# A change to a kernel

A Trainium2 kernel in Tile. Each change is traced through the code before it is run; then its result is given, and at the end why.

## The inputs

From the reference program:

~~~python
D_MODEL = 1024
BATCH = 1
SEQ = 1024
DEPTH = 2
CTX_LEN = 256
GRID_W = 64
EPS = 1e-6
N_MOD = 6
N_MIXERS = 4
GROUP_WIDTH = D_MODEL // N_MIXERS
MIX_WIDTH = N_MIXERS * GROUP_WIDTH
SSD_HEAD_DIM = 64
SSD_HEADS = GROUP_WIDTH // SSD_HEAD_DIM
SSD_GROUPS = 2
SSD_STATE = 128
SSD_CONV = 4
SSD_CHUNK = 128
SSD_CONV_CH = GROUP_WIDTH + 2 * SSD_GROUPS * SSD_STATE
SSD_IN = GROUP_WIDTH + SSD_CONV_CH + 2 * SSD_HEADS
LRU_WIDTH = GROUP_WIDTH
LRU_BLOCKS = 4
LRU_BLOCK_W = LRU_WIDTH // LRU_BLOCKS
LRU_CONV = 4
LRU_C = 8.0
LRU_IN = 2 * LRU_WIDTH
ATTN_HEAD_DIM = 64
ATTN_Q_HEADS = GROUP_WIDTH // ATTN_HEAD_DIM
ATTN_KV_HEADS = 2
ATTN_GQA = ATTN_Q_HEADS // ATTN_KV_HEADS
ATTN_IN = (ATTN_Q_HEADS + 2 * ATTN_KV_HEADS) * ATTN_HEAD_DIM
Q_BLOCK = 128
WINDOW = 128
ROPE_THETA = 10000.0
ROPE_AXIS_DIM = ATTN_HEAD_DIM // 2
IN_COLS = SSD_IN + LRU_IN + 2 * ATTN_IN
IN_SPLITS = (SSD_IN, SSD_IN + LRU_IN, SSD_IN + LRU_IN + ATTN_IN)
FFN_HIDDEN = 4 * D_MODEL
F32 = jnp.float32
~~~

The reference program's inputs, by name, type and shape:

~~~text
x: float32 [1, 1024, 1024]
c: float32 [1, 1024]
ctx: float32 [1, 256, 1024]
c_ctx: float32 [1024]
w_mod: float32 [2, 1024, 6144]
b_mod: float32 [2, 6144]
g_mix: float32 [2, 1024]
w_in: float32 [2, 1024, 2568]
ssd_conv_w: float32 [2, 4, 768]
ssd_conv_b: float32 [2, 768]
ssd_a_log: float32 [2, 2, 4]
ssd_dt_bias: float32 [2, 2, 4]
ssd_d: float32 [2, 4]
ssd_norm_g: float32 [2, 256]
lru_conv_w: float32 [2, 4, 256]
lru_conv_b: float32 [2, 256]
lru_lambda: float32 [2, 2, 256]
lru_w_a: float32 [2, 2, 4, 64, 64]
lru_b_a: float32 [2, 2, 256]
lru_w_i: float32 [2, 2, 4, 64, 64]
lru_b_i: float32 [2, 2, 256]
gqa_q_norm: float32 [2, 64]
gqa_k_norm: float32 [2, 64]
swa_q_norm: float32 [2, 64]
swa_k_norm: float32 [2, 64]
swa_sink: float32 [2, 4]
w_out: float32 [2, 1024, 1024]
g_ffn: float32 [2, 1024]
w_ffn1: float32 [2, 1024, 4096]
w_ffn2: float32 [2, 4096, 1024]
~~~

## The kernel

This version passes the check below. Parts that the changes do not touch are left out, as marked.

~~~python
from contextlib import ExitStack
import numpy as np
import concourse.bass as bass
from concourse import mybir
F32 = mybir.dt.float32
F32R = mybir.dt.float32r
AF = mybir.ActivationFunctionType
ALU = mybir.AluOpType
AX = mybir.AxisListType
P = 128
D = 1024
SEQ = 1024
CTX = 256
T = CTX + SEQ
KD = D // P
NT = T // P
DEPTH = 2
FFN = 4096
EPS = 1e-6
WU = 264
G_CTX = (0, 256)
G_LAT = ((256, 512), (768, 512))
G_ALL = (G_CTX,) + G_LAT
C_GMIX, C_GFFN, C_BMOD, C_SCW, C_SCB, C_SD, C_SG = 0, 8, 16, 64, 88, 94, 96
C_LCW, C_LCB, C_LAM, C_LBA, C_LBI, NPP = 98, 106, 108, 112, 116, 120
R_GC, R_GD, R_DTB, R_AL, R_SK, NRW = 0, 192, 384, 392, 400, 404
K_ID, K_ONE, K_LE, K_GE, K_WM, NCST = 0, 128, 256, 384, 512, 896
W_Z, W_X, W_B, W_C, W_DT = 0, 256, 512, 768, 1024
W_LG, W_LX, W_AC, W_AD = 1032, 1288, 1544, 2056
GELU_C = 0.7978845608028654
def f(ap):
    return ap.bitcast(F32)
class Net:
    def __init__(self, tc, ctx, I, out, dbg=None):
        self.tc, self.nc, self.I, self.out, self.dbg = tc, tc.nc, I, out, dbg or {}
        en = ctx.enter_context
        self.cp = en(tc.tile_pool(name="cp", bufs=1))
        self.up = en(tc.tile_pool(name="up", bufs=25))
        self.sp = en(tc.tile_pool(name="sp", bufs=16))
        self.wp = en(tc.tile_pool(name="wp", bufs=3))
        self.tp = en(tc.tile_pool(name="tp", bufs=6))
        self.pp = en(tc.tile_pool(name="pp", bufs=8, space=bass.MemoryType.PSUM))
        self.dp = en(tc.tile_pool(name="dp", bufs=1, space=bass.MemoryType.DRAM))
    def U(self, dt=F32):
        return self.up.tile([P, T], dt, tag="u", name="u")
    def S(self, n=512, dt=F32):
        return self.sp.tile([P, 512], dt, tag="s", name="s")[:, :n]
    def PS(self):
        return self.pp.tile([P, 512], F32, tag="ps", name="ps")
    def tiny(self, n, tag="t"):
        return self.tp.tile([P, 32], F32, tag=tag, name=tag)[:, :n]
    def const(self, shape, name, dt=F32):
        return self.cp.tile(list(shape), dt, tag=name, name=name)
    def copy_a(self, o, i, **k):
        self.nc.scalar.activation(o, i, AF.Copy, **k)
    def act(self, o, i, fn, **k):
        self.nc.scalar.activation(o, i, fn, **k)
    def stt(self, o, a, s, b, op0, op1):
        self.nc.vector.scalar_tensor_tensor(o, a, s, b, op0=op0, op1=op1)
    def mm3(self, o, ah, al, bh, bl, start, stop):
        mm = self.nc.tensor.matmul
        mm(o, ah, bh, start=start, stop=False)
        mm(o, ah, bl, start=False, stop=False)
        mm(o, al, bh, start=False, stop=stop)
    def save(self, name, ap):
        if name in self.dbg:
            self.nc.sync.dma_start(self.dbg[name], ap)
    def setup(self):
        nc = self.nc
        cst = self.const([P, NCST], "cst")
        nc.sync.dma_start(cst, self.I["cst"])
        self.ident = cst[:, K_ID:K_ID + P]
        self.ones = cst[:, K_ONE:K_ONE + P]
        self.le = cst[:, K_LE:K_LE + P]
# ... lines 75 to 88 left out
    def late_setup(self):
        nc = self.nc
        self.cos = self.const([P, 8, 64], "cos")
        nc.sync.dma_start(self.cos, self.I["cos"])
        self.sin = self.const([P, 8, 64], "sin")
        nc.sync.dma_start(self.sin, self.I["sin"])
# ... lines 95 to 97 left out
        pp = self.const([P, NPP], f"pp{l}")
# ... lines 99 to 105 left out
        sp = self.tiny(4)
# ... lines 107 to 113 left out
    def layer_rows(self, l):
        nc = self.nc
        p = self.L[l]
        rw = self.cp.tile([P, NRW], F32, tag="rw", name="rw")
        nc.sync.dma_start(rw, self.I["rw"][l:l + 1, :].to_broadcast([P, NRW]))
        ea = self.cp.tile([P, 8], F32, tag="ea", name="ea")
        self.act(ea, rw[:, R_AL:R_AL + 8], AF.Exp)
        p["rw"], p["ea"] = rw, ea
    def softplus(self, o, x, n):
        nc = self.nc
        tl = [self.tp.tile([P, 80], F32, tag="sf", name="sf", bufs=4)[:, :n] for _ in range(4)]
# ... lines 125 to 132 left out
        for c in (13.0, 11.0, 9.0, 7.0, 5.0, 3.0):
            self.stt(q, q, 1.0 / c, z, ALU.add, ALU.mult)
        self.stt(q, q, 1.0, s, ALU.add, ALU.mult)
        nc.vector.tensor_scalar(e, x, 0.0, None, op0=ALU.max)
        self.stt(o, q, 2.0, e, ALU.mult, ALU.add)
    def wsplit(self, loads, n):
        nc = self.nc
        raw = self.wp.tile([P, 4 * WU], F32, tag="raw", name="raw", bufs=2)[:, :n]
        for dst, src in loads(raw):
            nc.sync.dma_start(dst, src)
        wh = self.wp.tile([P, 4 * WU], F32R, tag="wh", name="wh")[:, :n]
        self.copy_a(wh, raw)
        wl = self.wp.tile([P, 4 * WU], F32R, tag="wl", name="wl")[:, :n]
        nc.gpsimd.tensor_sub(wl, raw, f(wh))
        return wh, wl
    def wcols(self, w, c0):
        return self.wsplit(lambda r: [(r.rearrange("p (k c) -> p k c", k=KD),
                                       w[:, c0:c0 + P].rearrange("(k p) c -> p k c", p=P))], 1024)
    def wrows(self, w, r0):
        return self.wsplit(lambda r: [(r, w[r0:r0 + P, :])], 1024)
    def mod_bank(self, l, b):
        nc = self.nc
        ps = self.PS()
        for k in range(KD):
            for hf in range(2):
                raw = self.wp.tile([P, 4 * WU], F32, tag="raw", name="raw", bufs=2)[:, :1024]
                c0 = 2048 * b + 1024 * hf
                nc.sync.dma_start(raw, self.I["w_mod"][l, k * P:(k + 1) * P, c0:c0 + 1024])
                for q in range(2):
                    cg = 2 * hf + q
                    nc.tensor.matmul(ps[32 * cg:32 * cg + 32, :], self.csil[:, k, :], raw[:, 512 * q:512 * q + 512],
                                     start=k == 0, stop=k == KD - 1, skip_group_check=True,
                                     tile_position=(0, 32 * cg))
        sb = self.S()
        self.copy_a(sb, ps)
        pt = self.PS()
        for q in range(4):
            nc.tensor.transpose(pt[:, q * P:(q + 1) * P], sb[:, q * P:(q + 1) * P], self.ident)
        m = self.L[l]["mods"]
        v = pt.rearrange("p (q c j) -> p c q j", q=4, c=4)[:, :, :, 0:2]
        bm = self.L[l]["pp"][:, C_BMOD + 16 * b:C_BMOD + 16 * b + 16].rearrange("p (c q) -> p c q", c=4)
        for st in range(2):
            nc.vector.tensor_add(m[:, 16 * b:16 * b + 16, st].rearrange("p (c q) -> p c q", c=4), v[:, :, :, st], bm)
    def mods(self, l, banks):
        nc = self.nc
        p = self.L[l]
        if "mods" not in p:
            p["mods"] = self.const([P, 48, 2], f"mods{l}")
            p["s"] = [self.const([P, 8, 2], f"ms{l}{i}") for i in range(2)]
        for b in banks:
            self.mod_bank(l, b)
            if b != 1:
                i, j, cg = (0, 1, C_GMIX) if b == 0 else (1, 4, C_GFFN)
                for st in range(2):
                    self.stt(p["s"][i][:, :, st], p["mods"][:, 8 * j:8 * j + 8, st], 1.0, p["pp"][:, cg:cg + 8],
                             ALU.add, ALU.mult)
    def load_x(self):
# ... lines 190 to 193 left out
        for t in range(NT):
            raw = self.wp.tile([P, 4 * WU], F32, tag="raw", name="raw", bufs=2)[:, :D]
            nc.sync.dma_start(raw, srcs[t])
            for hf in range(2):
                ps = self.PS()
                for q in range(4):
                    k = 4 * hf + q
# ... lines 201 to 208 left out
    def spill_x(self, xT):
        xd = []
        for k in range(KD):
            d = self.dp.tile([P, T], F32, tag=f"xd{self.nd}_{k}", name=f"xd{self.nd}_{k}")
            self.nc.sync.dma_start(d, xT[k])
            xd.append(d)
        self.nd += 1
        return xd
    nd = 0
    def unspill_x(self, xd, need_ctx):
        xT = []
        for k in range(KD):
            x = self.U()
            self.nc.sync.dma_start(x, xd[k])
            xT.append(x)
        return xT
    def norm(self, l, i, xT, groups):
        nc = self.nc
        p = self.L[l]
        hh = [self.U(F32R) for _ in range(KD)]
        hl = [self.U(F32R) for _ in range(KD)]
        for (t0, n) in groups:
            t = slice(t0, t0 + n)
            st = 1 if t0 < CTX else 0
            acc = self.S(n)
            for k in range(KD):
                if k == 0:
                    self.act(acc, xT[k][:, t], AF.Square)
                else:
                    sq = self.S(n)
                    self.act(sq, xT[k][:, t], AF.Square)
                    nc.vector.tensor_add(acc, acc, sq)
            nt = n // P
            pss = self.PS()
            for j in range(nt):
                nc.tensor.matmul(pss[:, j:j + 1], acc[:, j * P:(j + 1) * P], self.ones[:, 0:1], start=True, stop=True)
            ms = self.tiny(nt)
            nc.vector.tensor_scalar(ms, pss[:, :nt], 1.0 / D, EPS, op0=ALU.mult, op1=ALU.add)
            rs = self.tiny(nt)
            nc.gpsimd.tensor_tensor(rs, ms, self.mhalf.to_broadcast([P, nt]), op=ALU.pow)
            rb = self.PS()
            for j in range(nt):
                nc.tensor.transpose(rb[:, j * P:(j + 1) * P], rs[:, j:j + 1].to_broadcast([P, P]), self.ident)
            for k in range(KD):
                a = self.S(n)
                nc.vector.tensor_mul(a, xT[k][:, t], rb[:, :n])
                sc, sh = p["s"][i][:, k, st:st + 1], p["mods"][:, 24 * i + k, st:st + 1]
                nc.scalar.activation(hh[k][:, t], a, AF.Identity, scale=sc, bias=sh)
                nc.vector.tensor_scalar(a, a, sc, sh, op0=ALU.mult, op1=ALU.add)
                nc.gpsimd.tensor_sub(hl[k][:, t], a, f(hh[k][:, t]))
        return hh, hl
    def proj(self, w, h, groups, evac):
        hh, hl = h
        wh, wl = w
        for (t0, n) in groups:
            t = slice(t0, t0 + n)
            ps = self.PS()
            for k in range(KD):
                c = slice(k * P, k * P + P)
                self.mm3(ps[:, :n], wh[:, c], wl[:, c], hh[k][:, t], hl[k][:, t], k == 0, k == KD - 1)
            evac(ps[:, :n], t0, n)
    def conv(self, src, w, b, groups_lat_only=False):
        nc = self.nc
        o = self.U()
        segs = ((CTX, SEQ),) if groups_lat_only else ((0, CTX), (CTX, SEQ))
        for (t0, n) in segs:
            self.act(o[:, t0:t0 + n], src[:, t0:t0 + n], AF.Identity, scale=w[:, 2:3], bias=b)
            for k, s in ((0, -2), (1, -1), (3, 1)):
                a, e = t0 + max(0, -s), t0 + n - max(0, s)
                self.stt(o[:, a:e], src[:, a + s:e + s], w[:, k:k + 1], o[:, a:e], ALU.mult, ALU.add)
        return o
    def pcol(self, l, h, c0, groups):
        o = self.U()
        def ev(ps, t0, n):
            self.copy_a(o[:, t0:t0 + n], ps)
        self.proj(self.wcols(self.I["w_in"][l], c0), h, groups, ev)
        return o
    def unit_proj(self, l, h, base, kv, rope_r, with_dt):
# ... lines 287 to 292 left out
            def loads(r, kh=kh):
                r = r.rearrange("p (k c) -> p k c", k=4)
                def src(c0, n):
                    return w[512 * kh:512 * kh + 512, c0:c0 + n].rearrange("(k p) c -> p k c", p=P)
                ls = [(r[:, :, 0:128], src(base + 128 * kv, 128)),
                      (r[:, :, 128:192], src(base + 256 + 64 * kv, 64)),
                      (r[:, :, 192:256], src(base + 384 + 64 * kv, 64))]
                if with_dt:
                    ls.append((r[:, :, 256:264], src(W_DT, 8)))
                return ls
# ... lines 303 to 306 left out
        V = self.U(F32R).rearrange("p (c d) -> p c d", d=P)
        if with_dt:
            self.dtr = self.tp.tile([P, NT, 8], F32, tag="dtr", name="dtr", bufs=1)
        g = self.L[l]["rw"][:, rope_r:rope_r + 192]
        for tp in range(NT // 2):
# ... lines 312 to 344 left out
            nc.vector.tensor_mul(n1.rearrange("p (a g d) -> p a g d", a=2, d=64),
                                 qk.rearrange("p a (g d) -> p a g d", d=64),
                                 rs.rearrange("p (a g) -> p a g", a=2)[:, :, :, None].to_broadcast([P, 2, 3, 64]))
            n1v = n1.rearrange("p (a c) -> p a c", a=2)
            nc.gpsimd.tensor_mul(n1v, n1v, g[:, None, :].to_broadcast([P, 2, 192]))
            if tp > 0:
                ct = self.cos[:, 2 * tp - 2:2 * tp, :]
# ... lines 352 to 354 left out
                nc.vector.tensor_mul(n2.rearrange("p (a g d) -> p a g d", a=2, d=64), n14,
                                     ct[:, :, None, :].to_broadcast([P, 2, 3, 64]))
                n3 = self.S(384)
                for a in range(2):
# ... lines 359 to 361 left out
                    for hf in range(2):
                        nc.gpsimd.tensor_mul(y4[:, :, :, hf], x4[:, :, :, 1 - hf],
                                             s4[:, None, :, hf].to_broadcast([P, 3, 2, 16]))
                nc.vector.tensor_add(n2, n2, n3)
            else:
# ... lines 367 to 369 left out
            for a in range(2):
                s4, x3 = st[a], n2v[:, a].rearrange("p (g d) -> p g d", d=64)
                self.copy_a(s4[:, 0:2, 0].bitcast(F32R), x3[:, 0:2])
                self.copy_a(s4[:, 2, :, :].bitcast(F32R), x3[:, 2:3].to_broadcast([P, 2, 64]))
                nc.vector.tensor_sub(s4[:, 0:2, 1], x3[:, 0:2], s4[:, 0:2, 0])
                nc.vector.tensor_sub(s4[:, 3, :, :], x3[:, 2:3].to_broadcast([P, 2, 64]), s4[:, 2, :, :])
            for half in range(2):
                pt = self.PS()
                for gi in range(2):
                    for a in range(2):
                        nc.tensor.transpose(pt[:, gi * 256 + a * P:gi * 256 + a * P + P],
                                            st[a][:, 2 * half + gi].rearrange("p s d -> p (s d)"), self.ident)
                tk = slice(2 * tp * P, 2 * tp * P + 256)
                dst = qT if half == 0 else [kH, kL]
                self.copy_a(dst[0][:, tk], pt[:, 0:256])
                nc.vector.tensor_copy(dst[1][:, tk], pt[:, 256:512])
        return qT, kH, kL, V
    def attn_tile(self, unit, qt, banks, sink, mix):
        nc = self.nc
        qT, kH, kL, V = unit
        tq = slice(qt * P, qt * P + P)
        nb = len(banks)
        pr = []
        for hd in range(2):
            mx = self.tiny(nb + 1)
            src = []
            for b, (k0, n, mask) in enumerate(banks):
                ps = self.PS()[:, :n]
                ks = slice(k0, k0 + n)
                nc.tensor.matmul(ps, qT[hd][:, tq], kH[:, ks], start=True, stop=False)
                nc.tensor.matmul(ps, qT[hd][:, tq], kL[:, ks], start=False, stop=True)
                if mask is not None:
                    sb = self.S(n)
                    nc.vector.tensor_add(sb, ps, mask)
                    ps = sb
                nc.vector.reduce_max(mx[:, b:b + 1], ps, axis=AX.X)
                src.append(ps)
            nm = self.tiny(1)
            if sink is not None:
                nc.vector.tensor_copy(mx[:, nb:nb + 1], sink[:, hd:hd + 1])
                nc.vector.tensor_reduce(nm, mx, axis=AX.X, op=ALU.max, negate=True)
            else:
                nc.vector.tensor_reduce(nm, mx[:, :nb], axis=AX.X, op=ALU.max, negate=True)
            sm = self.tiny(nb + 1)
            pb = []
            for b, (k0, n, mask) in enumerate(banks):
                pe = self.S(n)
                self.act(pe, src[b], AF.Exp, bias=nm, accum_out=sm[:, b:b + 1])
                pb.append(pe)
            ns = nb
            if sink is not None:
                self.act(sm[:, nb:nb + 1], sink[:, hd:hd + 1], AF.Exp, bias=nm)
                ns = nb + 1
            sv = self.tiny(1)
            nc.vector.reduce_sum(sv, sm[:, :ns], axis=AX.X)
            nc.vector.reciprocal(sv, sv)
            for b, (k0, n, mask) in enumerate(banks):
                nc.gpsimd.tensor_scalar(pb[b], pb[b], sv, None, op0=ALU.mult)
            pr.append(pb)
        kcs = [(b, j, (k0 // P) + j) for b, (k0, n, _) in enumerate(banks) for j in range(n // P)]
        po = self.PS()
        for i in range(0, len(kcs), 2):
            two = kcs[i:i + 2]
            w = 256 * len(two)
            pt = self.PS()
            for e, (b, j, kc) in enumerate(two):
                for hd in range(2):
                    nc.tensor.transpose(pt[:, e * 256 + hd * P:e * 256 + hd * P + P], pr[hd][b][:, j * P:j * P + P],
                                        self.ident)
            th, tl = self.S(w, F32R), self.S(w, F32R)
            self.copy_a(th, pt[:, :w])
            nc.vector.tensor_sub(tl, pt[:, :w], f(th))
            for e, (b, j, kc) in enumerate(two):
                c = slice(e * 256, e * 256 + 256)
                nc.tensor.matmul(po[:, :256], V[:, kc, :], th[:, c], start=i + e == 0, stop=False)
                nc.tensor.matmul(po[:, :256], V[:, kc, :], tl[:, c], start=False, stop=i + e == len(kcs) - 1)
        lo = self.S(256)
        self.copy_a(lo[0:64], po[64:128, :256])
        for hd in range(2):
            nc.vector.tensor_add(mix[64 * hd:64 * hd + 64, tq], po[0:64, hd * P:hd * P + P], lo[0:64, hd * P:hd * P + P])
    def attention(self, l, unit, kind, kv, need_ctx):
        mix = self.U()
        sk = self.L[l]["rw"][:, R_SK + 2 * kv:R_SK + 2 * kv + 2]
        if need_ctx:
            for qt in range(2):
                self.attn_tile(unit, qt, [(0, 256, None)], sk if kind == "D" else None, mix)
        for qb in range(8):
            if kind == "C":
                banks, s = [(0, 512, None), (512, 512, None), (1024, 256, None)], None
            else:
                lo, hi = max(qb - 1, 0), min(qb + 2, 8)
                m0 = (lo - (qb - 1)) * P
                banks = [(CTX + lo * P, (hi - lo) * P, self.wmask[:, m0:m0 + (hi - lo) * P]), (0, 256, None)]
                s = sk
            self.attn_tile(unit, 2 + qb, banks, s, mix)
        return mix
    def ssd_dt(self, l):
        nc = self.nc
        p = self.L[l]
        c = {}
        def small(n):
            return self.tp.tile([P, NT, 2, 4], F32, tag=n, name=n, bufs=1)
        dt = small("dt")
        fl = "p c d h -> p (c d h)"
        self.softplus(dt.rearrange(fl), self.dtr.rearrange("p c d -> p (c d)"), 80)
        dA = small("dA")
        nc.vector.tensor_scalar(dA, dt, -1.0, None, op0=ALU.mult)
        nc.vector.tensor_mul(dA.rearrange("p c d h -> p c (d h)"), dA.rearrange("p c d h -> p c (d h)"),
                             p["ea"][:, None, :].to_broadcast([P, NT, 8]))
        ps = self.PS()
        for i, m in enumerate((self.le, self.ge, self.ones)):
            nc.tensor.matmul(ps[:, 80 * i:80 * i + 80], m, dA.rearrange(fl), start=True, stop=True)
        v = ps[:, 0:240].rearrange("p (i c d h) -> p i c d h", i=3, c=NT, d=2)
        ac = small("ac")
# ... lines 484 to 489 left out
        dc = small("dc")
        self.act(dc.rearrange(fl), ps[:, 160:240], AF.Exp)
        self.sd = dict(dt=dt, ac=ac, we=we, dc=dc)
        self.save(f"dt{l}", dt.rearrange(fl))
        self.save(f"ac{l}", ac.rearrange(fl))
    def ssd_unit(self, l, h, g, need_ctx):
        nc = self.nc
        p = self.L[l]
        hp, pp = p["hp"], p["pp"]
        lat_groups = G_ALL if need_ctx else G_LAT
        xyz = []
        for i, c0 in enumerate((W_X, W_B, W_C)):
            grp = lat_groups if i == 2 else G_ALL
            cc = 2 * i + g
            pre = self.pcol(l, h, c0 + P * g, grp)
            y = self.conv(pre, hp[:, 4 * cc:4 * cc + 4], hp[:, 24 + cc:25 + cc], groups_lat_only=(i == 2 and not need_ctx))
            for (t0, n) in grp:
                th = self.S(n)
                self.act(th, y[:, t0:t0 + n], AF.Tanh)
                self.stt(y[:, t0:t0 + n], th, 1.0, y[:, t0:t0 + n], ALU.add, ALU.mult)
            xyz.append(y)
        xT, bT, cT = xyz
        self.save(f"xT{l}{g}", xT)
        self.save(f"bT{l}{g}", bT)
        z = self.U()
        def evz(ps, t0, n):
            zh, th = self.S(n), self.S(n)
            self.copy_a(zh, ps, scale=0.5)
            self.act(th, ps, AF.Tanh, scale=0.5)
            self.stt(z[:, t0:t0 + n], th, 1.0, zh, ALU.add, ALU.mult)
        self.proj(self.wcols(self.I["w_in"][l], W_Z + P * g), h, lat_groups, evz)
        return xT, bT, cT, z
    def ssd_mix(self, l, g, ops, need_ctx):
        nc = self.nc
        pp = self.L[l]["pp"]
        xT, bT, cT, z = ops
        sd = self.sd
        hs = slice(2 * g, 2 * g + 2)
        HF = self.U().rearrange("p (c e) -> p c e", c=NT)
        HB = self.U().rearrange("p (c e) -> p c e", c=NT)
        SB = self.U().rearrange("p (c e) -> p c e", c=NT)
        X = self.U().rearrange("p (c e) -> p c e", c=NT)
        nc.vector.memset(HF[:, 0], 0.0)
        nc.vector.memset(HB[:, 1], 0.0)
        for c in range(NT):
            ck = slice(c * P, c * P + P)
            pt = self.PS()
            nc.tensor.transpose(pt[:, 0:P], xT[:, ck], self.ident)
            nc.tensor.transpose(pt[:, P:2 * P], bT[:, ck], self.ident)
            bk = self.S(P)
            self.copy_a(X[:, c], pt[:, 0:P])
            self.copy_a(bk, pt[:, P:2 * P])
            xw = self.S(256).rearrange("p (d h e) -> p d h e", d=2, h=2)
            for d in range(2):
                nc.gpsimd.tensor_mul(xw[:, d], X[:, c].rearrange("p (h e) -> p h e", h=2),
                                     sd["we"][:, c, d, hs][:, :, None].to_broadcast([P, 2, 64]))
            pst = self.PS()
            nc.tensor.matmul(pst[:, 0:256], bk, xw.rearrange("p d h e -> p (d h e)"), start=True, stop=True)
            if c + 1 < NT:
                for j in range(2):
                    e = slice(64 * j, 64 * j + 64)
                    self.stt(HF[:, c + 1, e], HF[:, c, e], sd["dc"][:, c, 0, 2 * g + j:2 * g + j + 1],
                             pst[:, 64 * j:64 * j + 64], ALU.mult, ALU.add)
            self.copy_a(SB[:, c], pst[:, P:2 * P])
        order = [1, 0] + list(range(NT - 1, 1, -1))
        for c, cn in zip(order[:-1], order[1:]):
            for j in range(2):
                e = slice(64 * j, 64 * j + 64)
                self.stt(HB[:, cn, e], HB[:, c, e], sd["dc"][:, c, 1, 2 * g + j:2 * g + j + 1], SB[:, c, e],
                         ALU.mult, ALU.add)
        yz = self.U()
        for (t0, n) in (G_ALL if need_ctx else G_LAT):
            py = self.PS()
            for c in range(t0 // P, (t0 + n) // P):
                ck = slice(c * P, c * P + P)
                oc = slice(c * P - t0, c * P - t0 + P)
                fb = self.PS()
                fb3 = fb.rearrange("p (q i) -> p q i", q=4)
                for d in range(2):
                    for j in range(2):
                        nc.tensor.transpose(fb3[:, 2 * d + j], sd["ac"][:, c, d, 2 * g + j:2 * g + j + 1].to_broadcast([P, P]),
                                            self.ident)
                ef = self.S()
                self.act(ef, fb, AF.Exp)
                ct = self.S()
                nc.vector.tensor_mul(ct.rearrange("p (q i) -> p q i", q=4), ef.rearrange("p (q i) -> p q i", q=4),
                                     cT[:, ck][:, None, :].to_broadcast([P, 4, P]))
                ds = self.S()
                for d in range(2):
                    for j in range(2):
                        q = 2 * d + j
                        a = sd["ac"][:, c, d, 2 * g + j:2 * g + j + 1]
                        nc.vector.tensor_scalar(ds[:, q * P:q * P + P], fb3[:, q], a, a, op0=ALU.min, op1=ALU.subtract)
                ee = self.S(256)
                nc.gpsimd.tensor_add(ee, ds[:, 0:256], ds[:, 256:512])
                self.act(ee, ee, AF.Exp)
                dm = self.S(256)
                for j in range(2):
                    e = slice(j * P, j * P + P)
                    hd = 2 * g + j
                    nc.gpsimd.tensor_scalar(dm[:, e], self.le, sd["dt"][:, c, 0, hd:hd + 1], None, op0=ALU.mult)
                    self.stt(dm[:, e], self.ge, sd["dt"][:, c, 1, hd:hd + 1], dm[:, e], ALU.mult, ALU.add)
                nc.gpsimd.tensor_mul(ee, ee, dm)
                pg = self.PS()
                nc.tensor.matmul(pg[:, 0:P], bT[:, ck], cT[:, ck], start=True, stop=True)
                mt = self.S(256)
                nc.vector.tensor_mul(mt.rearrange("p (q i) -> p q i", q=2), ee.rearrange("p (q i) -> p q i", q=2),
                                     pg[:, None, 0:P].to_broadcast([P, 2, P]))
                for j in range(2):
                    e = slice(64 * j, 64 * j + 64)
                    mms = [(X[:, c, e], mt[:, j * P:j * P + P])]
                    if c != 0:
                        mms.append((HF[:, c, e], ct[:, j * P:j * P + P]))
                    if c != 1:
                        mms.append((HB[:, c, e], ct[:, 256 + j * P:256 + j * P + P]))
                    for i, (lt, rh) in enumerate(mms):
                        nc.tensor.matmul(py[e, oc], lt, rh, start=i == 0, stop=i == len(mms) - 1,
                                         tile_position=(0, 64 * j), skip_group_check=True)
            t = slice(t0, t0 + n)
            yd = self.S(n)
            self.stt(yd, xT[:, t], pp[:, C_SD + g:C_SD + g + 1], py[:, :n], ALU.mult, ALU.add)
            nc.vector.tensor_mul(yz[:, t], yd, z[:, t])
        return yz
    def ssd_out(self, l, yz, need_ctx):
        nc = self.nc
        pp = self.L[l]["pp"]
        mix = [self.U() for _ in range(2)]
        for (t0, n) in (G_ALL if need_ctx else G_LAT):
            t = slice(t0, t0 + n)
            nt = n // P
            sq = self.S(n)
            s2 = self.S(n)
            self.act(sq, yz[0][:, t], AF.Square)
            self.act(s2, yz[1][:, t], AF.Square)
            nc.gpsimd.tensor_add(sq, sq, s2)
            pss = self.PS()
            for j in range(nt):
                nc.tensor.matmul(pss[:, j:j + 1], sq[:, j * P:(j + 1) * P], self.ones[:, 0:1], start=True, stop=True)
            ms, rs = self.tiny(nt), self.tiny(nt)
            nc.vector.tensor_scalar(ms, pss[:, :nt], 1.0 / 256.0, EPS, op0=ALU.mult, op1=ALU.add)
            nc.gpsimd.tensor_tensor(rs, ms, self.mhalf.to_broadcast([P, nt]), op=ALU.pow)
            rb = self.PS()
            for j in range(nt):
                nc.tensor.transpose(rb[:, j * P:(j + 1) * P], rs[:, j:j + 1].to_broadcast([P, P]), self.ident)
            for g in range(2):
                self.stt(mix[g][:, t], yz[g][:, t], pp[:, C_SG + g:C_SG + g + 1], rb[:, :n], ALU.mult, ALU.mult)
        return mix
    def lru_weights(self, l):
        nc = self.nc
        raw = self.wp.tile([P, 4 * WU], F32, tag="raw", name="raw", bufs=2)[:, :1024]
        nc.vector.memset(raw, 0.0)
        r3 = raw.rearrange("p (q c) -> p q c", q=8)
        for i, name in enumerate(("lru_w_a", "lru_w_i")):
            for d in range(2):
                for b in range(2):
# ... lines 645 to 647 left out
        wh = self.U(F32R)[:, :1024]
        wl = self.U(F32R)[:, :1024]
        self.copy_a(wh, raw)
        nc.gpsimd.tensor_sub(wl, raw, f(wh))
        return wh, wl
    def lru_unit(self, l, h, c, gw, need_ctx):
        nc = self.nc
        p = self.L[l]
        pp, hp, lk = p["pp"], p["hp"], p["lk"]
        lat_groups = G_ALL if need_ctx else G_LAT
        pre = self.pcol(l, h, W_LX + P * c, G_ALL)
        x = self.conv(pre, pp[:, C_LCW + 4 * c:C_LCW + 4 * c + 4], pp[:, C_LCB + c:C_LCB + c + 1])
        gl = self.U()
        def evg(ps, t0, n):
            gg, g2 = self.S(n), self.S(n)
            self.copy_a(gg, ps)
            self.act(g2, ps, AF.Square)
            nc.vector.tensor_scalar(g2, g2, 0.044715, 1.0, op0=ALU.mult, op1=ALU.add)
            nc.gpsimd.tensor_mul(g2, g2, gg)
            self.act(g2, g2, AF.Tanh, scale=GELU_C)
            self.stt(gl[:, t0:t0 + n], g2, 1.0, gg, ALU.add, ALU.mult)
# ... lines 669 to 672 left out
        wh, wl = gw
# ... lines 674 to 705 left out
        mix = self.U()
# ... lines 707 to 712 left out
    def spill(self, mix):
        d = self.dp.tile([P, T], F32, tag=f"m{self.nd}", name=f"m{self.nd}")
        self.nd += 1
        return d
    def store_mix(self, mix, need_ctx):
        d = self.spill(mix)
        t = slice(0 if need_ctx else CTX, T)
        self.nc.sync.dma_start(d[:, t], mix[:, t])
        return d
    def split_mix(self, m, need_ctx, in_dram=True):
        nc = self.nc
        t = slice(0 if need_ctx else CTX, T)
        if in_dram:
            x = self.U()
            nc.sync.dma_start(x[:, t], m[:, t])
        else:
            x = m
        mh, ml = self.U(F32R), self.U(F32R)
        self.copy_a(mh[:, t], x[:, t])
        nc.gpsimd.tensor_sub(ml[:, t], x[:, t], f(mh[:, t]))
        return mh, ml
    def acc_rows(self, l, gate, ws, acts, xT, groups, after=None):
        p = self.L[l]
        for (t0, n) in groups:
            st = 1 if t0 < CTX else 0
            t = slice(t0, t0 + n)
            for m in range(KD):
                ps = self.PS()
                c = slice(m * P, m * P + P)
                for j, (wh, wl) in enumerate(ws):
                    ah, al = acts[j](t0, n)
                    self.mm3(ps[:, :n], wh[:, c], wl[:, c], ah, al, j == 0, j == len(ws) - 1)
                self.stt(xT[m][:, t], ps[:, :n], p["mods"][:, 8 * gate + m, st:st + 1], xT[m][:, t], ALU.mult, ALU.add)
    def ffn(self, l, h, xT, groups):
        nc = self.nc
        w1, w2 = self.I["w_ffn1"][l], self.I["w_ffn2"][l]
        acts = {}
        def f1(fc):
            parts = {}
            def ev(ps, t0, n):
                r = self.S(n)
                self.act(r, ps, AF.Relu)
                nc.vector.tensor_mul(r, r, r)
                ah, al = self.S(n, F32R), self.S(n, F32R)
                self.copy_a(ah, r)
                nc.vector.tensor_sub(al, r, f(ah))
                parts[t0] = (ah, al)
            self.proj(self.wcols(w1, fc * P), h, groups, ev)
            return lambda t0, n: parts[t0]
        def f2(fs):
            ws = [self.wrows(w2, fc * P) for fc in fs]
            self.acc_rows(l, 5, ws, [acts.pop(fc) for fc in fs], xT, groups)
        NF = FFN // P
        for fc in range(NF):
            acts[fc] = f1(fc)
            if fc % 2 == 0 and fc >= 2:
                f2([fc - 2, fc - 1])
        f2([NF - 2, NF - 1])
    def layer(self, l, xT):
        need_ctx = l < DEPTH - 1
        groups = G_ALL if need_ctx else G_LAT
        self.layer_rows(l)
        h = self.norm(l, 0, xT, G_ALL)
        xd = self.spill_x(xT)
        del xT
        md = {}
        def attn(kind, kv, with_dt=False):
            base, rr = (W_AC, R_GC) if kind == "C" else (W_AD, R_GD)
            u = self.unit_proj(l, h, base, kv, rr, with_dt)
            if with_dt:
                self.ssd_dt(l)
            m = self.attention(l, u, kind, kv, need_ctx)
            self.save(f"mix{l}{kind}{kv}", m)
            return m
        md[4] = self.store_mix(attn("C", 0, True), need_ctx)
        yz = []
        for g in range(2):
            yz.append(self.ssd_mix(l, g, self.ssd_unit(l, h, g, need_ctx), need_ctx))
        for g, m in enumerate(self.ssd_out(l, yz, need_ctx)):
            self.save(f"mix{l}A{g}", m)
            md[g] = self.store_mix(m, need_ctx)
        gw = self.lru_weights(l)
        for c in range(2):
            m = self.lru_unit(l, h, c, gw, need_ctx)
            self.save(f"mix{l}B{c}", m)
            md[2 + c] = self.store_mix(m, need_ctx)
        if l == 0:
            self.mods(0, [1, 2])
        md[5] = self.store_mix(attn("C", 1), need_ctx)
        md[6] = self.store_mix(attn("D", 0), need_ctx)
        last = attn("D", 1)
        xT = self.unspill_x(xd, need_ctx)
        for pr in ((0, 1), (2, 3), (4, 5), (6, 7)):
            acts, ws = [], []
            for k in pr:
                mh, ml = self.split_mix(last if k == 7 else md[k], need_ctx, k != 7)
                acts.append(lambda t0, n, mh=mh, ml=ml: (mh[:, t0:t0 + n], ml[:, t0:t0 + n]))
                ws.append(self.wrows(self.I["w_out"][l], k * P))
            self.acc_rows(l, 2, ws, acts, xT, groups)
        h = self.norm(l, 1, xT, groups)
        if l + 1 < DEPTH:
            self.ffn_mods = True
        self.ffn(l, h, xT, groups)
        if l + 1 < DEPTH:
            self.mods(l + 1, [0, 1, 2])
        return xT
    def store_out(self, xT):
        nc = self.nc
        for t in range(2, NT):
            o = self.wp.tile([P, 4 * WU], F32, tag="raw", name="raw", bufs=2)[:, :D]
            for hf in range(2):
                ps = self.PS()
                for q in range(4):
                    k = 4 * hf + q
                    nc.tensor.transpose(ps[:, q * P:(q + 1) * P], xT[k][:, t * P:(t + 1) * P], self.ident)
                if hf:
                    nc.vector.tensor_copy(o[:, 512:1024], ps)
                else:
                    self.copy_a(o[:, 0:512], ps)
            nc.sync.dma_start(self.out[(t - 2) * P:(t - 1) * P, :], o)
    def run(self):
        self.setup()
        xT = self.load_x()
        self.mods(0, [0])
        self.late_setup()
        for l in range(DEPTH):
            xT = self.layer(l, xT)
        self.store_out(xT)
def build(tc, I, out, dbg=None):
    with ExitStack() as ctx:
        Net(tc, ctx, I, out, dbg).run()
# ... lines 844 to 860 left out
def layout(a):
    L = DEPTH
    def cols(v, n):
        return v.reshape(L, n, P).transpose(0, 2, 1)
    def taps(w, n):
        return w.reshape(L, 4, n, P).transpose(0, 3, 2, 1).reshape(L, P, 4 * n)
    pp = np.concatenate([
        cols(a["g_mix"], 8), cols(a["g_ffn"], 8), cols(a["b_mod"], 48),
        taps(a["ssd_conv_w"], 6), cols(a["ssd_conv_b"], 6), cols(np.repeat(a["ssd_d"], 64, axis=1), 2),
        cols(a["ssd_norm_g"], 2), taps(a["lru_conv_w"], 2), cols(a["lru_conv_b"], 2),
        cols(a["lru_lambda"].reshape(L, 512), 4), cols(a["lru_b_a"].reshape(L, 512), 4),
        cols(a["lru_b_i"].reshape(L, 512), 4)], axis=2)
# ... lines 873 to 880 left out
def kernel(**inputs):
# ... lines 882 to 887 left out
    I = {k: nc.dram_tensor("in_" + k, v.shape, mybir.dt.from_np(v.dtype), kind="ExternalInput").ap()
         for k, v in arrays.items()}
    out = nc.dram_tensor("out_0", (SEQ, D), F32, kind="ExternalOutput").ap()
# ... lines 891 to 895 left out
~~~

## The check

Each version is built for the chip and then run in the instruction-level simulator with its race detector on. The run must end, and the outputs must be finite and agree with the reference within bounds. A version can fail by a data race, a semaphore race, a deadlock, NaN or inf, wrong values, a read of memory that it has not written, or a refusal by the build. The simulator fills memory that was never written with NaN and refuses most reads of bytes that still belong to an earlier tile. Tile gives a tile its slot at its first write; tiles of one tag take their slots in the order in which the code first writes them, while other ready work may be reordered; a deadlock over slots is found when the kernel is built.

## Change 1, to the kernel above

~~~diff
--- before.py
+++ after.py
@@ -27,6 +27,7 @@
 K_ID, K_ONE, K_LE, K_GE, K_WM, NCST = 0, 128, 256, 384, 512, 896
 W_Z, W_X, W_B, W_C, W_DT = 0, 256, 512, 768, 1024
 W_LG, W_LX, W_AC, W_AD = 1032, 1288, 1544, 2056
+PSB = {"pm": 2, "qk": 3, "pt": 2, "po": 1}
 GELU_C = 0.7978845608028654
 def f(ap):
     return ap.bitcast(F32)
@@ -35,18 +36,20 @@
         self.tc, self.nc, self.I, self.out, self.dbg = tc, tc.nc, I, out, dbg or {}
         en = ctx.enter_context
         self.cp = en(tc.tile_pool(name="cp", bufs=1))
-        self.up = en(tc.tile_pool(name="up", bufs=25))
-        self.sp = en(tc.tile_pool(name="sp", bufs=16))
+        self.up = en(tc.tile_pool(name="up", bufs=24))
+        self.sp = en(tc.tile_pool(name="sp", bufs=10))
         self.wp = en(tc.tile_pool(name="wp", bufs=3))
         self.tp = en(tc.tile_pool(name="tp", bufs=6))
-        self.pp = en(tc.tile_pool(name="pp", bufs=8, space=bass.MemoryType.PSUM))
+        self.pp = en(tc.tile_pool(name="pp", bufs=1, space=bass.MemoryType.PSUM))
         self.dp = en(tc.tile_pool(name="dp", bufs=1, space=bass.MemoryType.DRAM))
     def U(self, dt=F32):
         return self.up.tile([P, T], dt, tag="u", name="u")
     def S(self, n=512, dt=F32):
         return self.sp.tile([P, 512], dt, tag="s", name="s")[:, :n]
-    def PS(self):
-        return self.pp.tile([P, 512], F32, tag="ps", name="ps")
+    def SP(self, n=512):
+        return self.sp.tile([P, 512], F32, tag="p", name="p", bufs=9)[:, :n]
+    def PS(self, tag="pm"):
+        return self.pp.tile([P, 512], F32, tag=tag, name=tag, bufs=PSB[tag])
     def tiny(self, n, tag="t"):
         return self.tp.tile([P, 32], F32, tag=tag, name=tag)[:, :n]
     def const(self, shape, name, dt=F32):
@@ -152,7 +155,7 @@
         return self.wsplit(lambda r: [(r, w[r0:r0 + P, :])], 1024)
     def mod_bank(self, l, b):
         nc = self.nc
-        ps = self.PS()
+        ps = self.PS("po")
         for k in range(KD):
             for hf in range(2):
                 raw = self.wp.tile([P, 4 * WU], F32, tag="raw", name="raw", bufs=2)[:, :1024]
@@ -165,7 +168,7 @@
                                      tile_position=(0, 32 * cg))
         sb = self.S()
         self.copy_a(sb, ps)
-        pt = self.PS()
+        pt = self.PS("pt")
         for q in range(4):
             nc.tensor.transpose(pt[:, q * P:(q + 1) * P], sb[:, q * P:(q + 1) * P], self.ident)
         m = self.L[l]["mods"]
@@ -239,14 +242,14 @@
                     self.act(sq, xT[k][:, t], AF.Square)
                     nc.vector.tensor_add(acc, acc, sq)
             nt = n // P
-            pss = self.PS()
+            pss = self.PS("po")
             for j in range(nt):
                 nc.tensor.matmul(pss[:, j:j + 1], acc[:, j * P:(j + 1) * P], self.ones[:, 0:1], start=True, stop=True)
             ms = self.tiny(nt)
             nc.vector.tensor_scalar(ms, pss[:, :nt], 1.0 / D, EPS, op0=ALU.mult, op1=ALU.add)
             rs = self.tiny(nt)
             nc.gpsimd.tensor_tensor(rs, ms, self.mhalf.to_broadcast([P, nt]), op=ALU.pow)
-            rb = self.PS()
+            rb = self.PS("pt")
             for j in range(nt):
                 nc.tensor.transpose(rb[:, j * P:(j + 1) * P], rs[:, j:j + 1].to_broadcast([P, P]), self.ident)
             for k in range(KD):
@@ -374,7 +377,7 @@
                 nc.vector.tensor_sub(s4[:, 0:2, 1], x3[:, 0:2], s4[:, 0:2, 0])
                 nc.vector.tensor_sub(s4[:, 3, :, :], x3[:, 2:3].to_broadcast([P, 2, 64]), s4[:, 2, :, :])
             for half in range(2):
-                pt = self.PS()
+                pt = self.PS("pt")
                 for gi in range(2):
                     for a in range(2):
                         nc.tensor.transpose(pt[:, gi * 256 + a * P:gi * 256 + a * P + P],
@@ -389,12 +392,12 @@
         qT, kH, kL, V = unit
         tq = slice(qt * P, qt * P + P)
         nb = len(banks)
-        pr = []
+        pr, rs = [], []
         for hd in range(2):
             mx = self.tiny(nb + 1)
             src = []
             for b, (k0, n, mask) in enumerate(banks):
-                ps = self.PS()[:, :n]
+                ps = self.PS("qk")[:, :n]
                 ks = slice(k0, k0 + n)
                 nc.tensor.matmul(ps, qT[hd][:, tq], kH[:, ks], start=True, stop=False)
                 nc.tensor.matmul(ps, qT[hd][:, tq], kL[:, ks], start=False, stop=True)
@@ -413,7 +416,7 @@
             sm = self.tiny(nb + 1)
             pb = []
             for b, (k0, n, mask) in enumerate(banks):
-                pe = self.S(n)
+                pe = self.SP(n)
                 self.act(pe, src[b], AF.Exp, bias=nm, accum_out=sm[:, b:b + 1])
                 pb.append(pe)
             ns = nb
@@ -423,15 +426,14 @@
             sv = self.tiny(1)
             nc.vector.reduce_sum(sv, sm[:, :ns], axis=AX.X)
             nc.vector.reciprocal(sv, sv)
-            for b, (k0, n, mask) in enumerate(banks):
-                nc.gpsimd.tensor_scalar(pb[b], pb[b], sv, None, op0=ALU.mult)
+            rs.append(sv)
             pr.append(pb)
         kcs = [(b, j, (k0 // P) + j) for b, (k0, n, _) in enumerate(banks) for j in range(n // P)]
-        po = self.PS()
+        po = self.PS("po")
         for i in range(0, len(kcs), 2):
             two = kcs[i:i + 2]
             w = 256 * len(two)
-            pt = self.PS()
+            pt = self.PS("pt")
             for e, (b, j, kc) in enumerate(two):
                 for hd in range(2):
                     nc.tensor.transpose(pt[:, e * 256 + hd * P:e * 256 + hd * P + P], pr[hd][b][:, j * P:j * P + P],
@@ -443,10 +445,14 @@
                 c = slice(e * 256, e * 256 + 256)
                 nc.tensor.matmul(po[:, :256], V[:, kc, :], th[:, c], start=i + e == 0, stop=False)
                 nc.tensor.matmul(po[:, :256], V[:, kc, :], tl[:, c], start=False, stop=i + e == len(kcs) - 1)
+        rb = self.PS("pt")
+        for hd in range(2):
+            nc.tensor.transpose(rb[:, hd * P:hd * P + P], rs[hd].to_broadcast([P, P]), self.ident)
         lo = self.S(256)
         self.copy_a(lo[0:64], po[64:128, :256])
+        nc.vector.tensor_add(lo[0:64], po[0:64, :256], lo[0:64])
         for hd in range(2):
-            nc.vector.tensor_add(mix[64 * hd:64 * hd + 64, tq], po[0:64, hd * P:hd * P + P], lo[0:64, hd * P:hd * P + P])
+            nc.vector.tensor_mul(mix[64 * hd:64 * hd + 64, tq], lo[0:64, hd * P:hd * P + P], rb[0:64, hd * P:hd * P + P])
     def attention(self, l, unit, kind, kv, need_ctx):
         mix = self.U()
         sk = self.L[l]["rw"][:, R_SK + 2 * kv:R_SK + 2 * kv + 2]
@@ -527,13 +533,14 @@
         hs = slice(2 * g, 2 * g + 2)
         HF = self.U().rearrange("p (c e) -> p c e", c=NT)
         HB = self.U().rearrange("p (c e) -> p c e", c=NT)
-        SB = self.U().rearrange("p (c e) -> p c e", c=NT)
         X = self.U().rearrange("p (c e) -> p c e", c=NT)
         nc.vector.memset(HF[:, 0], 0.0)
         nc.vector.memset(HB[:, 1], 0.0)
+        order = [1, 0] + list(range(NT - 1, 1, -1))
+        nxt = dict(zip(order[:-1], order[1:]))
         for c in range(NT):
             ck = slice(c * P, c * P + P)
-            pt = self.PS()
+            pt = self.PS("pt")
             nc.tensor.transpose(pt[:, 0:P], xT[:, ck], self.ident)
             nc.tensor.transpose(pt[:, P:2 * P], bT[:, ck], self.ident)
             bk = self.S(P)
@@ -543,27 +550,27 @@
             for d in range(2):
                 nc.gpsimd.tensor_mul(xw[:, d], X[:, c].rearrange("p (h e) -> p h e", h=2),
                                      sd["we"][:, c, d, hs][:, :, None].to_broadcast([P, 2, 64]))
-            pst = self.PS()
+            pst = self.PS("pt")
             nc.tensor.matmul(pst[:, 0:256], bk, xw.rearrange("p d h e -> p (d h e)"), start=True, stop=True)
             if c + 1 < NT:
                 for j in range(2):
                     e = slice(64 * j, 64 * j + 64)
                     self.stt(HF[:, c + 1, e], HF[:, c, e], sd["dc"][:, c, 0, 2 * g + j:2 * g + j + 1],
                              pst[:, 64 * j:64 * j + 64], ALU.mult, ALU.add)
-            self.copy_a(SB[:, c], pst[:, P:2 * P])
-        order = [1, 0] + list(range(NT - 1, 1, -1))
+            if c in nxt:
+                self.copy_a(HB[:, nxt[c]], pst[:, P:2 * P])
         for c, cn in zip(order[:-1], order[1:]):
             for j in range(2):
                 e = slice(64 * j, 64 * j + 64)
-                self.stt(HB[:, cn, e], HB[:, c, e], sd["dc"][:, c, 1, 2 * g + j:2 * g + j + 1], SB[:, c, e],
+                self.stt(HB[:, cn, e], HB[:, c, e], sd["dc"][:, c, 1, 2 * g + j:2 * g + j + 1], HB[:, cn, e],
                          ALU.mult, ALU.add)
         yz = self.U()
         for (t0, n) in (G_ALL if need_ctx else G_LAT):
-            py = self.PS()
+            py = self.PS("po")
             for c in range(t0 // P, (t0 + n) // P):
                 ck = slice(c * P, c * P + P)
                 oc = slice(c * P - t0, c * P - t0 + P)
-                fb = self.PS()
+                fb = self.PS("qk")
                 fb3 = fb.rearrange("p (q i) -> p q i", q=4)
                 for d in range(2):
                     for j in range(2):
@@ -590,7 +597,7 @@
                     nc.gpsimd.tensor_scalar(dm[:, e], self.le, sd["dt"][:, c, 0, hd:hd + 1], None, op0=ALU.mult)
                     self.stt(dm[:, e], self.ge, sd["dt"][:, c, 1, hd:hd + 1], dm[:, e], ALU.mult, ALU.add)
                 nc.gpsimd.tensor_mul(ee, ee, dm)
-                pg = self.PS()
+                pg = self.PS("pt")
                 nc.tensor.matmul(pg[:, 0:P], bT[:, ck], cT[:, ck], start=True, stop=True)
                 mt = self.S(256)
                 nc.vector.tensor_mul(mt.rearrange("p (q i) -> p q i", q=2), ee.rearrange("p (q i) -> p q i", q=2),
@@ -622,13 +629,13 @@
             self.act(sq, yz[0][:, t], AF.Square)
             self.act(s2, yz[1][:, t], AF.Square)
             nc.gpsimd.tensor_add(sq, sq, s2)
-            pss = self.PS()
+            pss = self.PS("po")
             for j in range(nt):
                 nc.tensor.matmul(pss[:, j:j + 1], sq[:, j * P:(j + 1) * P], self.ones[:, 0:1], start=True, stop=True)
             ms, rs = self.tiny(nt), self.tiny(nt)
             nc.vector.tensor_scalar(ms, pss[:, :nt], 1.0 / 256.0, EPS, op0=ALU.mult, op1=ALU.add)
             nc.gpsimd.tensor_tensor(rs, ms, self.mhalf.to_broadcast([P, nt]), op=ALU.pow)
-            rb = self.PS()
+            rb = self.PS("pt")
             for j in range(nt):
                 nc.tensor.transpose(rb[:, j * P:(j + 1) * P], rs[:, j:j + 1].to_broadcast([P, P]), self.ident)
             for g in range(2):
@@ -767,6 +774,8 @@
             acts[fc] = f1(fc)
             if fc % 2 == 0 and fc >= 2:
                 f2([fc - 2, fc - 1])
+            if l + 1 < DEPTH and fc in (8, 14, 20):
+                self.mods(l + 1, [(fc - 8) // 6])
         f2([NF - 2, NF - 1])
     def layer(self, l, xT):
         need_ctx = l < DEPTH - 1
@@ -810,11 +819,7 @@
                 ws.append(self.wrows(self.I["w_out"][l], k * P))
             self.acc_rows(l, 2, ws, acts, xT, groups)
         h = self.norm(l, 1, xT, groups)
-        if l + 1 < DEPTH:
-            self.ffn_mods = True
         self.ffn(l, h, xT, groups)
-        if l + 1 < DEPTH:
-            self.mods(l + 1, [0, 1, 2])
         return xT
     def store_out(self, xT):
         nc = self.nc
~~~

### Trace

1. Hunks in order.
 - `PSB` gives four PSUM tags: pm 2, qk 3, pt 2, po 1.
 - Pools: `up` goes from 25 to 24 slots, tag `s` from 16 to 10, new tag `p` has 9, and `pp` is split by tag.
 - `mod_bank`: `ps` moves to po, `pt` to pt.
 - `norm`: `pss` to po, `rb` to pt.
 - `unit_proj`: transposes to pt.
 - `attn_tile`: scores to qk, `pe` to `SP`. The gpsimd scaling is removed, `rs` keeps `sv`, and a transposed reciprocal `rb` multiplies at the end.
 - `ssd_mix`: `SB` is removed, and backward states are put in `HB[:, nxt[c]]` and updated in place. PSUM tags are pt, po and qk.
 - `ssd_out`: `pss` to po, `rb` to pt.
 - `ffn`: `self.mods(l + 1, ...)` at fc 8, 14 and 20. `layer` loses the trailing `mods` and the unused flag.

2. PSUM space. 2+3+2+1 = 8 banks of 2 KiB, and each tile is [P,512] fp32, one bank. The sum is exactly the eight banks, so PSUM fits.

3. SBUF space. `up` loses 5120 B per partition; `s`+`p` is 19*2048 = 38912 against 32768, so the net is +1024 B. Visible sums:
 - up 122880, sp 38912, wp 2*4224+6*4224 = 33792.
 - tp: t 768, sf 1280, dtr 320, five `small` 1600.
 - cp: cst 3584, cos and sin 4096, pp 960, rw 1616, ea 32, mods 768, ms 256.
 
 These give 210864 B. `csil` has 32 columns per k to fill 32 output partitions, so 1024 B more: 211888. The usable size is about 208 KiB. `hp`, `lk`, `mhalf` and perhaps others sit in left-out lines (setup, layer_params, ssd_dt). The remaining bytes, about 1,000, cannot be checked to the end. This stays open as a small risk.

4. `attn_tile`, kind C, banks of 512, 512, 256. Head 0 takes three qk banks, and each is freed by its `AF.Exp`. Head 1 takes the same three next. `pe` needs 2*3 = 6 of 9 `p` slots. Does any qk tile wait for something later? The Exp needs `nm`, which comes from the reduce_max of all three, and all three fit. With a mask, `sb` takes a slot of `s` and frees the bank. No cycle here.

5. Normalisation at the end. `po` holds V-weighted unnormalised exp sums, partitions 0..63 and 64..127, and `lo[0:64]` becomes their sum. `rs[hd].to_broadcast([P, P])` is transposed so that `rb[:, hd*P + i]` is the reciprocal for query i, on every partition. `tensor_add` takes one PSUM input (`po`) and one SBUF input, and `tensor_mul` takes `lo` and `rb`, also one PSUM input. VectorE may take one tensor input from PSUM, so both are legal. Columns are hd*P..hd*P+128 in both operands. The algebra matches, since the scale is per query and linear. `sv` is in tag `t` with 6 slots. Per head the order is mx, nm, sm, sv; at head 1, sv0, mx1, nm1, sm1, sv1 are 5 live at most. It fits.

6. `ssd_mix` states. `order` = 1,0,9,8,...,2, so `nxt` = {1:0, 0:9, 9:8, ..., 3:2}. Chunk 2 has no successor and `if c in nxt` skips it. `HB[:, 0]` gets the state of chunk 1, `HB[:, 9]` that of chunk 0. `HB[:, 1]` is the memset zero and nobody overwrites it. The loop adds `HB[:, c] * dc` to `HB[:, cn]` in order, the same recurrence as with `SB`. In-place with equal offsets is clean, so the values are right.

7. `up` slots in the same function, at g = 1. Who is live when `yz` is first written?
 - `h`: `hh` 8 + `hl` 8 = 16; `lru_unit` and the later `attn` calls still read them.
 - `yz[0]` of g = 0: 1; `ssd_out` reads it after this.
 - `xT`, `bT`, `cT`, `z`: 4. All are read in every group: `xT[:, t]`, `bT[:, ck]`, `cT[:, ck]`, `z[:, t]`.
 - `HF`, `HB`, `X`: 3, read by the `mms` of every group, the last included.
 
 That is 24. Then `nc.vector.tensor_mul(yz[:, t], yd, z[:, t])` at the end of the first group (0,256) is the first write of the new `yz` and needs slot 25. The pool now has `bufs=24`.

8. Can any of the 24 be released first? The next group, (256,512), still reads `xT`, `z`, `HF`, `HB`, `X`, `bT`, `cT`. Could those groups run ahead of the blocked write and finish their reads? `z` is read only by the `tensor_mul` into `yz[:, t]`, which itself needs the slot, so `z` stays. The other six might be released if later groups' matmuls ran ahead. `py` is tag po with one bank. Group 0's `py` is read by `self.stt(yd, ...)`, which needs only an `s` slot, so po is freed. Group 1's `py` can fill and its `yd` be computed, then group 2's likewise, holding three `yd` tiles of 10.

9. Correction to step 7: with that run-ahead the scheduler could finish all groups' chunk work, release `HF`, `HB`, `X`, `bT`, `cT` and `xT`, and then write `yz`. VectorE work for those chunks would have to be placed ahead of the waiting multiply. Other ready work may be reordered, so this point is a real squeeze but not certain deadlock. In the loop each chunk takes ef, ct, ds, ee, dm, mt from `s`, six tiles. With two or three `yd` held, that is 8 or 9 of 10. It may pass.

10. `ffn` at l = 0, three groups, tag `s` with 10 slots. `f1(fc)` keeps `ah, al` per group until f2, 6 tiles per fc. After f1(0): 6 held. f1(1) group 0: r, ah, al, then r is freed: 8 held. f1(1) group 1: r is the 9th, ah the 10th, and `al` needs an 11th while `nc.vector.tensor_sub(al, r, f(ah))` still reads r and f2 still needs ah. Here the write waits.

11. Who can free an `s` slot? Only `f2([0, 1])`, which reads the tiles of fc 0 and 1. Its first group (0,256) needs only the 4 tiles already written, so could it run ahead? It needs PSUM: `ps = self.PS()` in `acc_rows`, tag pm, 2 slots. The code writes pm in the order f1(1)g0, f1(1)g1, f1(1)g2, f1(2)g0, f1(2)g1, f1(2)g2, then f2. f1(1)g1's bank is freed by its Relu. f1(1)g2's bank is filled, and its Relu needs an `s` slot that comes after `al`. f1(2)g0 takes the other bank, and its Relu waits too. f1(2)g1 cannot get a bank, and f2's tile is behind it.

12. The cycle is closed: `al` of f1(1)g1 waits for f2 group 0; f2 waits for pm; the two pm banks wait for Relu outputs in `s`; those come behind `al`. Does the old version break it? There, 16 slots of `s` hold f1(0), f1(1) and f1(2)g0 (14), then r and ah; eight PSUM slots let f2's first tile pass the two or so stuck banks, so f2 group 0 frees 4. This difference shows reordering could save the old one but not this one, as first writes within pm keep code order.

13. The new `mods` calls at fc 8, 14, 20 lie beyond the stuck point. `mods` tiles for layer 1 need `self.L[1]["pp"]`, loaded by a left-out function; not followed.

14. Weighing. The values in attention and the SSD states hold, and PSUM space fits. Step 9 is a possible stall, step 12 a certain one on every order that keeps first writes of a tag in code order. Slot deadlock is found at build, ahead of any simulated value. The remaining doubt is the unseen SBUF bytes of step 3, which would give a refusal instead. Forecast: the build finds a deadlock over the `s` and `pm` slots in the first layer's FFN, if not already over `u` in `ssd_mix`.

Verdict before the run: it deadlocks (chance of passing: 4 in 100).

### Result

The version deadlocked.

~~~text
DeadlockException: Deadlock detected!
Tile s_10561 (needed by I-10563, InstTensorTensor from kernel.py::765) is waiting for a slot of tag 's' (without tag= or offset=, a tile's tag is its name) of pool 'sp' (bufs=10); all of that tag's slots are held by s_10426, s_10427, s_10458, s_10459, s_10490, s_10491, s_10528, s_10529, s_10557, s_10560.
Tile wh_10904 (needed by I-10905, InstActivation from kernel.py::58) is waiting for a slot of tag 'wh' (without tag= or offset=, a tile's tag is its name) of pool 'wp' (bufs=3); all of that tag's slots are held by wh_10598, wh_10700, wh_10706.
Tile pm_10634 (needed by I-10635, InstMatmult from kernel.py::65) is waiting for a slot of tag 'pm' (without tag= or offset=, a tile's tag is its name) of pool 'pp' (bufs=2); all of that tag's slots are held by pm_10564, pm_10602.
Tile raw_11106 (needed by I-11107, InstDMACopy from kernel.py::145) is waiting for a slot of tag 'raw' (without tag= or offset=, a tile's tag is its name) of pool 'wp' (bufs=2); all of that tag's slots are held by raw_10902, raw_11004.
If the tiles on a line above must be live at the same time, raise bufs= for their tag or give some of them another tag.
  line 896, in kernel: with tile.TileContext(nc) as tc:
~~~

## Trying a fix

Steps 10 to 12 found it. `s_10561` is `al` of f1(1), group (256,512); `s_10557` and `s_10560` are its `r` and `ah`, and `pm_10634` is the bank queued behind `pm_10564` and `pm_10602`. A repair must seat three chunks' pairs; tag `p` stands idle here.

~~~diff
--- before.py
+++ after.py
@@ -47,6 +47,6 @@
     def S(self, n=512, dt=F32):
         return self.sp.tile([P, 512], dt, tag="s", name="s")[:, :n]
-    def SP(self, n=512):
-        return self.sp.tile([P, 512], F32, tag="p", name="p", bufs=9)[:, :n]
+    def SP(self, n=512, dt=F32):
+        return self.sp.tile([P, 512], dt, tag="p", name="p", bufs=9)[:, :n]
     def PS(self, tag="pm"):
         return self.pp.tile([P, 512], F32, tag=tag, name=tag, bufs=PSB[tag])
@@ -761,5 +761,5 @@
                 self.act(r, ps, AF.Relu)
                 nc.vector.tensor_mul(r, r, r)
-                ah, al = self.S(n, F32R), self.S(n, F32R)
+                ah, al = self.S(n, F32R), self.SP(n, F32R)
                 self.copy_a(ah, r)
                 nc.vector.tensor_sub(al, r, f(ah))
~~~

Before each `f2`, at most three chunks of three groups are live: nine `al` fill the nine `p` slots, and nine `ah` plus one `r` fill the ten `s` slots. So `f1(2)` finishes without `f2` and its `pm` banks drain. Both counts are exact, with no spare; SBUF use is unchanged. Left from steps 3 and 9 are layer 1's `ssd_mix`, with 25 `u` tiles that need run-ahead, and the unseen SBUF sum. Layer 0 got past the same squeeze. Chance of passing: 86 in 100.

The patched version passed the check.

The run confirms that the deadlock is gone and that layer 1's `ssd_mix` and the SBUF sum give no fault; the patched version was not run on a chip. The patch cures the fault: the tiles held now fit in code order. It adds no bytes and gives up no part of the change, only the spare slots of `p` during the FFN. `ssd_mix` at g = 1 still asks for 25 `u` tiles of 24 and relies on later groups running ahead. An earlier release would mend that; another slot takes 5120 B per partition, which by step 3's sum would first have to be freed elsewhere. The words "A repair must seat three chunks' pairs" are too strict: fewer slots do where `f2` can run ahead and release tiles, as the kernel before the change shows with 16 slots for a peak of 19.

## Why change 1 failed

The deciding rule, that first writes within a tag keep code order, is stated with the check: `f2` could not take a `pm` bank past the earlier `proj` tiles. Before the change, `s` was short too, with a peak of 19 tiles against 16 slots. There the eight shared PSUM slots likely let `f2` run ahead and release `s` tiles.

On a chip. The build stops while the instructions are being ordered, so no program exists and nothing reaches a chip.

The trace in hindsight. Steps 10 to 12 decided it, and the message bears them out. One count is off: step 12's "two or so stuck banks" in the original kernel is one, since `f1(2)` group 1's Relu has its `r` as the 15th tile and only group 2's bank waits.

The stall that step 9 left possible did not occur: no line of the message names tag `u`, and the patched version passes with the same `ssd_mix` and 24 slots. Step 3's byte doubt, which rests on left-out lines, is settled by the patched version, whose pool sizes are unchanged. Step 13's left-out parameter load also gives no fault there.

To carry over. When a change cuts or splits the slots of a shared tag, count every tile held across the producers written before their consumer, including the temporary. If they do not all fit, check whether each tag that the consumer itself writes, in PSUM or SBUF, leaves it a slot to run ahead.
